# AdaLN modulation matmuls rewritten: weights stationary, sums written as columns into PSUM bank 6, row staging and turn step removed

A Trainium2 kernel in raw Bass, reviewed for correctness before it was run.

## The reference

~~~python
import jax, jax.numpy as jnp
from jax import lax
import numpy as np
D_MODEL = 1024
BATCH = 1
SEQ = 1024
DEPTH = 2
CTX_LEN = 256
GRID_W = 64
N_MIXERS = 3
EPS = 1e-6
CONV_WIDTH = 31
HEAD_DIM = 64
N_Q_HEADS = D_MODEL // HEAD_DIM
N_KV_HEADS = N_Q_HEADS // 4
Q_PER_KV = N_Q_HEADS // N_KV_HEADS
WINDOW = 128
ATTN_BLOCK = 128
ROPE_BASE = 10000.0
GMLP_CHUNK = 128
GMLP_WIDTH = 2 * D_MODEL
GMLP_GROUP_DIM = 128
GMLP_GROUPS = GMLP_WIDTH // GMLP_GROUP_DIM
FFN_DIM = 2816
FFN_CONV_WIDTH = 3
kernel_name = "hybrid_interleaved_conv_swa_gmlp_dit"
def rms_norm(x, g):
    xf = x.astype(jnp.float32)
    y = xf * lax.rsqrt(jnp.mean(xf * xf, axis=-1, keepdims=True) + EPS)
    return (y * g.astype(jnp.float32)).astype(x.dtype)
def layer_norm(x, g, b):
    xf = x.astype(jnp.float32)
    mu = jnp.mean(xf, axis=-1, keepdims=True)
    var = jnp.mean(jnp.square(xf - mu), axis=-1, keepdims=True)
    y = (xf - mu) * lax.rsqrt(var + EPS)
    return (y * g.astype(jnp.float32) + b.astype(jnp.float32)).astype(x.dtype)
def depthwise_conv(x, w, b):
    k = w.shape[0]
    half = (k - 1) // 2
    y = lax.conv_general_dilated(
        x, w[:, None, :].astype(x.dtype), window_strides=(1,), padding=[(half, half)],
        dimension_numbers=("NWC", "WIO", "NWC"), feature_group_count=x.shape[-1])
    return y + b
def axial_rope_tables(rows):
    row = jnp.repeat(jnp.arange(rows), GRID_W).astype(jnp.float32)
    col = jnp.tile(jnp.arange(GRID_W), rows).astype(jnp.float32)
    axis_dim = HEAD_DIM // 2
    inv_freq = ROPE_BASE ** (-jnp.arange(0, axis_dim, 2, dtype=jnp.float32) / axis_dim)
    ang_r = row[:, None] * inv_freq[None, :]
    ang_c = col[:, None] * inv_freq[None, :]
    ang = jnp.concatenate([ang_r, ang_r, ang_c, ang_c], axis=-1)
    return jnp.cos(ang), jnp.sin(ang)
def rotate_half(x):
    x1, x2 = jnp.split(x, 2, axis=-1)
    return jnp.concatenate([-x2, x1], axis=-1)
def apply_axial_rope(x, cos, sin):
    xr, xc = jnp.split(x, 2, axis=-1)
    rot = jnp.concatenate([rotate_half(xr), rotate_half(xc)], axis=-1)
    out = x * cos[None, :, None, :] + rot * sin[None, :, None, :]
    return out.astype(x.dtype)
def adaln_params(cond, w, b):
    mod = (jax.nn.silu(cond) @ w + b)[:, None, :]
    return jnp.split(mod, 6, axis=-1)
def conformer_conv(h, w_in, b_in, dw_w, dw_b, ln_g, ln_b, w_out, b_out):
    a, gt = jnp.split(h @ w_in + b_in, 2, axis=-1)
    z = a * jax.nn.sigmoid(gt)
    z = depthwise_conv(z, dw_w, dw_b)
    z = jax.nn.silu(layer_norm(z, ln_g, ln_b))
    return z @ w_out + b_out
def chunk_gmlp(h, w_in, b_in, ln_g, ln_b, w_s, b_s, w_out):
    bsz, length, _ = h.shape
    u, v = jnp.split(jax.nn.gelu(h @ w_in + b_in), 2, axis=-1)
    v = layer_norm(v, ln_g, ln_b)
    v = v.reshape(bsz, length // GMLP_CHUNK, GMLP_CHUNK, GMLP_GROUPS, GMLP_GROUP_DIM)
    s = jnp.einsum("gpq,bnqgc->bnpgc", w_s, v) + b_s.T[None, None, :, :, None]
    s = s.reshape(bsz, length, GMLP_WIDTH)
    return (u * s) @ w_out
def windowed_gqa(h, hc, w_qkv, sink, w_o, cos, sin, ctx_out):
    bsz, length, _ = h.shape
    n_ctx = hc.shape[1]
    nb = length // ATTN_BLOCK
    q_dim = N_Q_HEADS * HEAD_DIM
    kv_dim = N_KV_HEADS * HEAD_DIM
    scale = HEAD_DIM ** -0.5
    neg = jnp.float32(-1e30)
    q, k, v = jnp.split(h @ w_qkv, [q_dim, q_dim + kv_dim], axis=-1)
    q = apply_axial_rope(q.reshape(bsz, length, N_Q_HEADS, HEAD_DIM), cos, sin)
    k = apply_axial_rope(k.reshape(bsz, length, N_KV_HEADS, HEAD_DIM), cos, sin)
    v = v.reshape(bsz, length, N_KV_HEADS, HEAD_DIM)
    if ctx_out:
        qc, kc, vc = jnp.split(hc @ w_qkv, [q_dim, q_dim + kv_dim], axis=-1)
    else:
        kc, vc = jnp.split(hc @ w_qkv[:, q_dim:], 2, axis=-1)
    kc = kc.reshape(bsz, n_ctx, N_KV_HEADS, HEAD_DIM)
    vc = vc.reshape(bsz, n_ctx, N_KV_HEADS, HEAD_DIM)
    sink_f = sink.astype(jnp.float32).reshape(N_KV_HEADS, Q_PER_KV)
    pad = ((0, 0), (ATTN_BLOCK, ATTN_BLOCK), (0, 0), (0, 0))
    kp = jnp.pad(k, pad).reshape(bsz, nb + 2, ATTN_BLOCK, N_KV_HEADS, HEAD_DIM)
    vp = jnp.pad(v, pad).reshape(bsz, nb + 2, ATTN_BLOCK, N_KV_HEADS, HEAD_DIM)
    band = lambda t: jnp.concatenate([t[:, :-2], t[:, 1:-1], t[:, 2:]], axis=2)
    kw, vw = band(kp), band(vp)
    qb = q.reshape(bsz, nb, ATTN_BLOCK, N_KV_HEADS, Q_PER_KV, HEAD_DIM)
    s_win = jnp.einsum("bnqhgd,bnkhd->bnhgqk", qb, kw).astype(jnp.float32) * scale
    s_ctx = jnp.einsum("bnqhgd,bkhd->bnhgqk", qb, kc).astype(jnp.float32) * scale
    q_off = jnp.arange(ATTN_BLOCK)[:, None] + ATTN_BLOCK
    k_off = jnp.arange(3 * ATTN_BLOCK)[None, :]
    in_window = jnp.abs(q_off - k_off) <= WINDOW
    key_abs = (jnp.arange(nb)[:, None] - 1) * ATTN_BLOCK + jnp.arange(3 * ATTN_BLOCK)[None, :]
    valid = (key_abs >= 0) & (key_abs < length)
    mask = in_window[None] & valid[:, None, :]
    s_win = jnp.where(mask[None, :, None, None], s_win, neg)
    sk = sink_f[None, None, :, :, None, None]
    m = jnp.maximum(jnp.maximum(s_win.max(-1, keepdims=True), s_ctx.max(-1, keepdims=True)), sk)
    p_win = jnp.exp(s_win - m)
    p_ctx = jnp.exp(s_ctx - m)
    inv = 1.0 / (p_win.sum(-1, keepdims=True) + p_ctx.sum(-1, keepdims=True) + jnp.exp(sk - m))
    o = (jnp.einsum("bnhgqk,bnkhd->bnqhgd", p_win * inv, vw)
         + jnp.einsum("bnhgqk,bkhd->bnqhgd", p_ctx * inv, vc))
    y = o.astype(h.dtype).reshape(bsz, length, q_dim) @ w_o
    if not ctx_out:
        return y, None
    qc = qc.reshape(bsz, n_ctx, N_KV_HEADS, Q_PER_KV, HEAD_DIM)
    sc = jnp.einsum("bqhgd,bkhd->bhgqk", qc, kc).astype(jnp.float32) * scale
    skc = sink_f[None, :, :, None, None]
    mc = jnp.maximum(sc.max(-1, keepdims=True), skc)
    pc = jnp.exp(sc - mc)
    pc = pc / (pc.sum(-1, keepdims=True) + jnp.exp(skc - mc))
    oc = jnp.einsum("bhgqk,bkhd->bqhgd", pc, vc).astype(hc.dtype)
    yc = oc.reshape(bsz, n_ctx, q_dim) @ w_o
    return y, yc
def conv_ffn(h, w_up, conv_w, conv_b, w_down):
    z = depthwise_conv(h @ w_up, conv_w, conv_b)
    gate, val = jnp.split(z, 2, axis=-1)
    return (jax.nn.silu(gate) * val) @ w_down
def setup_inputs(seed: int = 0) -> dict:
    key = jax.random.key(seed)
    keys = jax.random.split(key, 32)
    ks = [keys[i] for i in range(32)]
    counter = [0]
    def nrm(shape, s):
        k = ks[counter[0]]
        counter[0] += 1
        return jax.random.normal(k, shape, jnp.float32) * s
    D = D_MODEL
    n_a = len(range(0, DEPTH, N_MIXERS))
    n_b = len(range(1, DEPTH, N_MIXERS))
    n_c = len(range(2, DEPTH, N_MIXERS))
    qkv_dim = (N_Q_HEADS + 2 * N_KV_HEADS) * HEAD_DIM
    return {
        "x": nrm((BATCH, SEQ, D), 1.0),
        "c": nrm((BATCH, D), 1.0),
        "ctx": nrm((BATCH, CTX_LEN, D), 1.0),
        "c_ctx": nrm((D,), 1.0),
        "ada_w": nrm((DEPTH, D, 6 * D), 0.5 * D ** -0.5),
        "ada_b": nrm((DEPTH, 6 * D), 0.02),
        "norm_g": 1.0 + nrm((DEPTH, 4, D), 0.02),
        "ffn_w_up": nrm((DEPTH, D, 2 * FFN_DIM), D ** -0.5),
        "ffn_conv_w": nrm((DEPTH, FFN_CONV_WIDTH, 2 * FFN_DIM), FFN_CONV_WIDTH ** -0.5),
        "ffn_conv_b": nrm((DEPTH, 2 * FFN_DIM), 0.02),
        "ffn_w_down": nrm((DEPTH, FFN_DIM, D), FFN_DIM ** -0.5),
        "cm_w_in": nrm((n_a, D, 2 * D), D ** -0.5),
        "cm_b_in": nrm((n_a, 2 * D), 0.02),
        "cm_dw_w": nrm((n_a, CONV_WIDTH, D), CONV_WIDTH ** -0.5),
        "cm_dw_b": nrm((n_a, D), 0.02),
        "cm_ln_g": 1.0 + nrm((n_a, D), 0.02),
        "cm_ln_b": nrm((n_a, D), 0.02),
        "cm_w_out": nrm((n_a, D, D), D ** -0.5),
        "cm_b_out": nrm((n_a, D), 0.02),
        "attn_w_qkv": nrm((n_b, D, qkv_dim), D ** -0.5),
        "attn_sink": nrm((n_b, N_Q_HEADS), 0.5),
        "attn_w_o": nrm((n_b, N_Q_HEADS * HEAD_DIM, D), D ** -0.5),
        "gm_w_in": nrm((n_c, D, 2 * GMLP_WIDTH), D ** -0.5),
        "gm_b_in": nrm((n_c, 2 * GMLP_WIDTH), 0.02),
        "gm_ln_g": 1.0 + nrm((n_c, GMLP_WIDTH), 0.02),
        "gm_ln_b": nrm((n_c, GMLP_WIDTH), 0.02),
        "gm_w_s": nrm((n_c, GMLP_GROUPS, GMLP_CHUNK, GMLP_CHUNK), GMLP_CHUNK ** -0.5),
        "gm_b_s": 1.0 + nrm((n_c, GMLP_GROUPS, GMLP_CHUNK), 0.02),
        "gm_w_out": nrm((n_c, GMLP_WIDTH, D), GMLP_WIDTH ** -0.5),
    }
def reference(x, c, ctx, c_ctx, ada_w, ada_b, norm_g, ffn_w_up, ffn_conv_w, ffn_conv_b, ffn_w_down,
              cm_w_in, cm_b_in, cm_dw_w, cm_dw_b, cm_ln_g, cm_ln_b, cm_w_out, cm_b_out,
              attn_w_qkv, attn_sink, attn_w_o,
              gm_w_in, gm_b_in, gm_ln_g, gm_ln_b, gm_w_s, gm_b_s, gm_w_out):
    length = x.shape[1]
    ROWS = length // GRID_W
    cos, sin = axial_rope_tables(ROWS)
    ctx_readers = [i for i in range(DEPTH) if i % N_MIXERS == 1]
    last_reader = max(ctx_readers) if ctx_readers else -1
    h, hc = x, ctx
    for i in range(DEPTH):
        kind, j = i % N_MIXERS, i // N_MIXERS
        use_ctx = i <= last_reader
        ctx_full = i < last_reader
        sh1, sc1, g1, sh2, sc2, g2 = adaln_params(c, ada_w[i], ada_b[i])
        a = rms_norm(h, norm_g[i, 0]) * (1.0 + sc1) + sh1
        if use_ctx:
            csh1, csc1, cg1, csh2, csc2, cg2 = adaln_params(c_ctx[None, :], ada_w[i], ada_b[i])
            ac = rms_norm(hc, norm_g[i, 0]) * (1.0 + csc1) + csh1
        if kind == 0:
            cm = (cm_w_in[j], cm_b_in[j], cm_dw_w[j], cm_dw_b[j], cm_ln_g[j], cm_ln_b[j], cm_w_out[j], cm_b_out[j])
            y = conformer_conv(a, *cm)
            yc = conformer_conv(ac, *cm) if ctx_full else None
        elif kind == 1:
            y, yc = windowed_gqa(a, ac, attn_w_qkv[j], attn_sink[j], attn_w_o[j], cos, sin, ctx_full)
        else:
            gm = (gm_w_in[j], gm_b_in[j], gm_ln_g[j], gm_ln_b[j], gm_w_s[j], gm_b_s[j], gm_w_out[j])
            y = chunk_gmlp(a, *gm)
            yc = chunk_gmlp(ac, *gm) if ctx_full else None
        h = h + g1 * rms_norm(y, norm_g[i, 1])
        f = conv_ffn(rms_norm(h, norm_g[i, 2]) * (1.0 + sc2) + sh2,
                     ffn_w_up[i], ffn_conv_w[i], ffn_conv_b[i], ffn_w_down[i])
        h = h + g2 * rms_norm(f, norm_g[i, 3])
        if ctx_full:
            hc = hc + cg1 * rms_norm(yc, norm_g[i, 1])
            fc = conv_ffn(rms_norm(hc, norm_g[i, 2]) * (1.0 + csc2) + csh2,
                          ffn_w_up[i], ffn_conv_w[i], ffn_conv_b[i], ffn_w_down[i])
            hc = hc + cg2 * rms_norm(fc, norm_g[i, 3])
    return h
_drawn_inputs = setup_inputs
def setup_inputs(seed=0):
    import zlib
    import numpy as np
    out = dict(_drawn_inputs(seed))
    spreads = {}
    factors = {'norm_g': 3.151,
     'ffn_conv_b': 5.347,
     'cm_b_in': 7.487,
     'cm_dw_b': 4.276,
     'cm_ln_g': 7.075,
     'cm_ln_b': 7.895,
     'cm_b_out': 4.562,
     'attn_sink': 64.0}
    for name, (base, spread) in spreads.items():
        noise = np.random.default_rng([zlib.crc32(name.encode()), seed]).standard_normal(out[name].shape)
        drawn = base * np.exp(spread * noise) if base else spread * noise
        out[name] = __import__('jax').numpy.asarray(drawn.astype(out[name].dtype))
    for name, factor in factors.items():
        out[name] = (out[name] * factor).astype(out[name].dtype)
    return out
~~~

## The kernel before

This version passed the check below.

Parts that the change does not touch are left out, as marked.

~~~python
from contextlib import ExitStack
import numpy as np
import concourse.bass as bass
from concourse import mybir
ALU = mybir.AluOpType
ACT = mybir.ActivationFunctionType
F32 = mybir.dt.float32
F32R = mybir.dt.float32r
BF16 = mybir.dt.bfloat16
AX_X = mybir.AxisListType.X
ds = bass.ds
P = 128
D = 1024
KT = D // P
LAT, CTX = 1024, 256
TOK = LAT + CTX
FFN = 2816
FT = FFN // P
CW = 31
PAD = CW // 2
N_EVEN, N_ODD = CW // 2 + 2, CW // 2
HD = 64
NQ, NKV = 16, 4
QPK = NQ // NKV
BLK = 128
NB = LAT // BLK
NEG = -1e30
EPS = 1e-6
GROUPS = [(0, 8), (8, 7), (15, 7)]
N_MOD = 48
ADA_FIRST = 8
ADA_PER = (3, 2)
assert ADA_FIRST + KT * sum(ADA_PER) == N_MOD
ZC = PAD + LAT + PAD + CTX + PAD
CC = LAT + PAD + CTX
LAG = 5
VEC = {}
# ... lines 38 to 45 left out
NV = _vec_layout()
# ... lines 47 to 52 left out
UNIT_AT, N_UNITS = stream_units()
def plan():
    A, B = dict(t0=0, n=640), dict(t0=640, n=640)
# ... lines 56 to 95 left out
    for x in ph:
        x.update(at)
        at["q"] += x.get("pairs", 0)
        at["s"] += steps.get(x["kind"], 0)
        at["n"] += x["kind"] in ("pre", "ln")
        if x["kind"] == "ffn":
            at["p"] += FT
# ... lines 103 to 107 left out
        if x["kind"] == "qkv":
            x["list"] = []
            for n in range(2 * x["pairs"]):
                at_unit = 2 * x["order"][n // 2] + n % 2
                kind = "kvqqqq"[at_unit // 2]
                latent = x["chunk"]["t0"] < LAT
                u = dict(kind=kind, tile=at_unit % 2 if at_unit < 4 else at_unit - 4, roped=latent and kind != "v",
                         r=at["r"], k=at["k"], v=at["v"], free=released[n % 2])
                if u["roped"]:
# ... lines 117 to 125 left out
                x["list"].append(u)
    return ph, at["q"]
def backbone(nc, xT, wstream, adastream, vec, consts, bconsts, rope, out):
    ph, n_pairs = plan()
    with ExitStack() as ctx:
        at = [(nc.sbuf_base + 31) // 32 * 32]
        def take(nbytes):
            a = at[0]
            at[0] += (nbytes + 31) // 32 * 32
            assert at[0] <= nc.sbuf_usable_end, at[0]
            return a
        def sb(name, shape, dt, offset):
            return nc.alloc_sbuf_tensor_at(name, shape, dt, offset=offset)
        h = sb("h", [P, KT, TOK], F32, take(KT * TOK * 4))
        rA, rZ, rY, rF, rW = (take(n) for n in (2 * KT * 644 * 4, KT * ZC * 4, KT * CC * 4, 4 * 2592, 6 * KT * P * 4))
        a_hi = sb("a_hi", [P, KT, 644], F32R, rA)
        a_lo = sb("a_lo", [P, KT, 644], F32R, rA + KT * 644 * 4)
        ada_first = sb("ada_first", [P, ADA_FIRST, KT, 2 * P], F32, rA)
        z = sb("z", [P, KT, ZC], F32, rZ)
        c = sb("c", [P, KT, CC], F32, rY)
        ada_slot = [[c[:, :, CC - 512:CC - 256], c[:, :, CC - 256:CC], z[:, :, 2 * PAD + LAT:2 * PAD + LAT + CTX]],
                    [z[:, :, 0:256], z[:, :, 256:512]]]
        assert 3 * PAD + 640 < 2 * PAD + LAT and CC - 512 >= 640 - PAD and 512 <= 640 - PAD
        z_hi = sb("z_hi", [P, 8, 640], F32R, rZ)
        z_lo = sb("z_lo", [P, 8, 640], F32R, rZ + 8 * 640 * 4)
        ug = sb("ug", [P, 648], F32, rF)
        uv = sb("uv", [P, 648], F32, rF + 2592)
        cg = sb("cg", [P, 640], F32, rF + 2 * 2592)
        cv = sb("cv", [P, 640], F32, rF + 2 * 2592 + 2560)
        dw_acc = sb("dw_acc", [P, CC - 640 + PAD], F32, rF + 2 * 2592)
        ada_row = sb("ada_row", [2, 2, 2 * P], F32, rF + 2 * 2592 + 2688)
        assert (CC - 640 + PAD) * 4 <= 2688 and 2 * 2592 + 2688 + 2048 <= 4 * 2592
        raw = sb("raw", [P, 2, KT, P], F32, rW)
        w_hi = sb("w_hi", [P, 2, KT, P], F32R, rW + 2 * KT * P * 4)
        w_lo = sb("w_lo", [P, 2, KT, P], F32R, rW + 4 * KT * P * 4)
        qs_hi = sb("qs_hi", [P, NQ, BLK], F32R, rA)
        qs_lo = sb("qs_lo", [P, NQ, BLK], F32R, rA + 8192)
        prob = [sb(f"prob{j}", [P, QPK, 5 * BLK], F32, rA + 16384 + 10240 * j) for j in range(2)]
        o_hi = sb("o_hi", [P, KT, 512], F32R, rA)
        o_lo = sb("o_lo", [P, KT, 512], F32R, rA + 16384)
        o32 = sb("o32", [P, KT, 512], F32, rZ)
        rb = [sb(f"rb{j}", [P, 512], F32, rZ + 2048 * j) for j in range(2)]
        tb = [sb(f"tb{j}", [P, 512], F32, rZ + 4096 + 2048 * j) for j in range(2)]
        qh = [sb(f"q{'AB'[j]}", [P, KT, 512], F32, rZ + 16384 * (j + 1)) for j in range(2)]
        o_out = [o32, qh[0]]
        ks = sb("ks", [P, NKV, TOK], F32R, rZ + 49152)
        v_sb = sb("v_sb", [P, TOK // BLK, NKV * HD], F32, rZ + 49152 + 20480)
        assert rZ + 49152 + 20480 + 10240 <= rF
        rope_sb = sb("rope_sb", [P, 2, LAT], F32, rF)
        pT = sb("pT", [P, 5, QPK * BLK], F32, rF)
        wide = {"y3": sb("y3", [P, KT, 640], F32, rZ), "t3": sb("t3", [P, KT, 640], F32, rZ + KT * 640 * 4),
                "y4": sb("y4", [P, KT, 644], F32, rY), "t4": sb("t4", [P, KT, 644], F32, rY + KT * 644 * 4),
                "yA": sb("yA", [P, KT, 512], F32, rZ + 49152), "qB": qh[1], "o32": o32}
        def wide_ap(name, w):
            if name[:2] == "c_":
                return c[:, :, CC - 640:CC] if name == "c_tail" else c[:, :, 0:w]
            return wide[name][:, :, 0:w]
        rms = sb("rms", [P, 644], F32, take(644 * 4))
        vec_sb = sb("vec_sb", [P, NV], F32, take(NV * 4))
        cst = sb("cst", [P, 3, P], F32, take(3 * P * 4))
        bcst = sb("bcst", [P, 3, P], BF16, take(3 * P * 2))
        silu_c = sb("silu_c", [P, KT, 2], F32, take(64))
        mod = [sb(f"mod{l}", [P, 2, 48], F32, take(384)) for l in range(2)]
        u_edge = sb("u_edge", [P, 2 * FT], F32, take(8 * FT))
        eps_t = sb("eps_t", [P, 1], F32, take(4))
        soft = sb("soft", [P, 5, 2, QPK], F32, take(160))
        ones, ident, rot = (cst[:, i, :] for i in range(3))
        b_ident, mask_left, mask_right = (bcst[:, i, :] for i in range(3))
        PS = ctx.enter_context(nc.psum_tensor("PS", [P, 8, 512], F32))
        def sem(name):
            return ctx.enter_context(nc.semaphore(name))
        loaded = [sem(f"loaded{j}") for j in range(2)]
        hi_ready, lo_ready = sem("hi_ready"), sem("lo_ready")
        unit_done, evacuated = sem("unit_done"), sem("evacuated")
        ada_begun = [sem(f"ada_begun{j}") for j in range(4)]
        ada_loaded = [sem(f"ada_loaded{j}") for j in range(3)]
        ada_used, mod_ready, cond_ready = sem("ada_used"), sem("mod_ready"), sem("cond_ready")
        row_ready, ada_turned = sem("row_ready"), sem("ada_turned")
        const_loaded, rope_loaded = sem("const_loaded"), sem("rope_loaded")
        h_loaded = [sem(f"h_loaded{n}") for n in range(2)]
        eps_set, pad_set = sem("eps_set"), sem("pad_set")
        norm_step = sem("norm_step")
        in_normed, in_modulated, in_hi, in_lo = sem("in_normed"), sem("in_modulated"), sem("in_hi"), sem("in_lo")
        glu_done, dw_even, dw_odd = sem("glu_done"), sem("dw_even"), sem("dw_odd")
        gate_conv, val_conv = sem("gate_conv"), sem("val_conv")
        silu_done, prod_done = sem("silu_done"), sem("prod_done")
        zh_done, zl_done, y_added = sem("zh_done"), sem("zl_done"), sem("y_added")
        rot_done, rope_step = sem("rot_done"), sem("rope_step")
        k_hi, k_lo = sem("k_hi"), sem("k_lo")
        v_turned, v_stored = sem("v_turned"), sem("v_stored")
        qs_cut, qs_ready = sem("qs_cut"), sem("qs_ready")
        scored, max_ready, neg_max = sem("scored"), sem("max_ready"), sem("neg_max")
        exp_done, sink_shifted, sink_done = sem("exp_done"), sem("sink_shifted"), sem("sink_done")
        den_ready, inv_ready, prob_scaled = sem("den_ready"), sem("inv_ready"), sem("prob_scaled")
        turned, pT_ready, pv_done, o_stored = sem("turned"), sem("pT_ready"), sem("pv_done"), sem("o_stored")
        o_hi_ready, o_lo_ready = sem("o_hi_ready"), sem("o_lo_ready")
        first_final, stored = sem("first_final"), sem("stored")
        def above_zero(value):
            return not isinstance(value, int) or value > 0
        def repeat(eng, n, body):
            body(0)
# ... lines 227 to 232 left out
                    body(i)
            else:
                repeat(eng, n, body)
        def first_of(i):
            return isinstance(i, int) and i == 0
        def col(name, n):
            return vec_sb[:, ds(VEC[name][0] + n, 1)]
        def two(ap2, w):
            return ap2.rearrange("p (a b) -> p a b", a=2)
        def slot(j, w):
            return PS[:, 2 * j:2 * j + 2, 0:w // 2]
        def ada_sums(tile, n):
            return PS[:, 5, ds(512 - 4 * N_MOD + 2 * tile, 2 * n)]
        def misc(w, bank=4):
            return PS[:, bank:bank + 2, 0:w // 2]
        def segments(t0, w):
            out = []
            if t0 < LAT:
                out.append((0, min(w, LAT - t0), 0))
            if t0 + w > LAT:
                out.append((max(0, LAT - t0), min(w, t0 + w - LAT), 1))
            return out
        def c_parts(t0, w):
            return [(t0 + o + (PAD if cond else 0), o, n) for o, n, cond in segments(t0, w)]
        def wide_rms(ap, w):
            return ap.unsqueeze(1).to_broadcast([P, KT, w])
        def attn_keys(n):
            window = [b for b in (n - 1, n, n + 1) if 0 <= b < NB]
            masks = {2 + i: (mask_left if b < n else mask_right) for i, b in enumerate(window) if b != n}
            return [LAT // BLK, LAT // BLK + 1] + window, masks
        block = ctx.enter_context(nc.Block())
        @block.sync
        def _(sp):
# ... lines 266 to 268 left out
            for j in range(4):
                n = ADA_FIRST // 4
                if j == 1:
                    sp.dma_start(h[:, :, 0:640], xT[:, :, 0:640]).then_inc(h_loaded[0], 16)
                sp.dma_start(ada_first[:, n * j:n * j + n], adastream[n * j:n * j + n].rearrange("g p k n -> p g k n")).then_inc(ada_begun[j], 16)
            for x in ph:
                if "pairs" not in x:
# ... lines 276 to 289 left out
        def _(pool):
            nc.gpsimd.memset(eps_t[:], EPS).then_inc(eps_set, 1)
            pool.wait_ge(ada_used, ADA_FIRST)
            for o in (0, PAD + LAT, 2 * PAD + LAT + CTX):
                last = nc.gpsimd.memset(z[:, :, o:o + PAD], 0.0)
            last.then_inc(pad_set, 1)
            for x in ph:
                if x["kind"] == "glu":
                    if x["chunk"]["t0"] == 0:
                        pool.wait_ge(in_lo, 4 * x["n"])
                    else:
                        pool.wait_ge(dw_even, N_EVEN * KT)
                        pool.wait_ge(mod_ready, 4)
                    def load(i, x=x, n=x["ada_per"], slots=ada_slot[x["chunk"]["t0"] > 0]):
                        for r in range(n):
                            if not first_of(i):
                                pool.wait_ge(ada_used, x["ada"] + n * (i - 1) + r + 1)
                            pool.dma_start(slots[r], adastream[x["ada"] + n * i + r]).then_inc(ada_loaded[r], 16)
                    repeat(pool, 8, load)
                if x["kind"] != "attn":
                    continue
                for g in range(16):
                    G = 16 * x["a"] + g
# ... lines 313 to 316 left out
                        nc.gpsimd.tensor_scalar(pr, pr, soft[:, 4, g % 2, hh:hh + 1], 1.0, ALU.mult,
                                                ALU.mult).then_inc(prob_scaled, 1)
        @block.scalar
        def _(act):
            A = nc.scalar.activation
            def split(q, j):
                if isinstance(q, int) and q >= n_pairs:
                    return
                act.wait_ge(loaded[j], 16 * q + 16)
                if above_zero(2 * q + j - 1):
                    act.wait_ge(unit_done, 2 * q + j - 1)
                A(w_hi[:, j], raw[:, j], ACT.Copy).then_inc(hi_ready, 1)
            def ada_rows_out(g):
                act.wait_ge(ada_used, g + 1)
                if above_zero(g - 1):
                    act.wait_ge(ada_turned, g - 1)
                A(ada_row[:, g % 2], PS[0:2, 6 + g % 2, 0:2 * P], ACT.Copy).then_inc(row_ready, 1)
            def squares(x, src, t):
                if above_zero(x["s"]):
                    act.wait_ge(norm_step, x["s"])
                if above_zero(x["n"]):
                    act.wait_ge(in_lo, 4 * x["n"])
                A(t, src, ACT.Square).then_inc(norm_step, 1)
            def root(s, w, bank=4):
                act.wait_ge(norm_step, s)
                A(two(rms[:, 0:w], w), misc(w, bank), ACT.Sqrt, bias=eps_t[:]).then_inc(norm_step, 1)
            def chunk_of(x):
                return x["chunk"]["t0"], x.get("w", x["chunk"]["n"])
            def pre_squares(x):
                t0, w = chunk_of(x)
# ... lines 347 to 349 left out
                if x["t"] == "c_tail":
                    act.wait_ge(ada_used, ADA_FIRST + KT * ADA_PER[0])
                if x["t"] == "o32" and x["r"]:
                    act.wait_ge(rope_step, 3 * x["r"])
# ... lines 354 to 358 left out
            def high_part(x, t, m):
                act.wait_ge(in_modulated, 4 * x["n"] + m + 1)
                A(a_hi[:, 2 * m:2 * m + 2, 0:t.shape[2]], t[:, 2 * m:2 * m + 2], ACT.Copy).then_inc(in_hi, 1)
            def pre_tiles(x, m):
                t0, w = chunk_of(x)
# ... lines 364 to 370 left out
                for k in (2 * m, 2 * m + 1):
                    for o, n, cnd in segments(t0, w):
                        md = mod[x["layer"]][:, cnd, 24 * x["which"]:24 * x["which"] + 24]
                        last = A(t[:, k, o:o + n], t[:, k, o:o + n], ACT.Identity, scale=md[:, 8 + k:9 + k], bias=md[:, k:k + 1])
                last.then_inc(in_modulated, 1)
# ... lines 376 to 391 left out
                act.dma_start(out[:, :, t0:t0 + w], h[:, :, t0:t0 + w]).then_inc(stored, 16)
            act.wait_ge(const_loaded, 48)
            act.wait_ge(eps_set, 1)
            cond = vec_sb[:, VEC["cond"][0]:VEC["cond"][0] + 16].rearrange("p (k a) -> p k a", a=2)
            A(silu_c[:], cond, ACT.Silu).then_inc(cond_ready, 1)
            for x in ph:
                if "hosted" in x:
                    continue
                kind, q0, s, ch = x["kind"], x["q"], x["s"], x.get("chunk")
                if kind in ("pre", "post", "ln"):
                    t0, w = ch["t0"], x.get("w", ch["n"])
                if kind == "pre":
                    if "mod" in x:
                        ada_rows_out(0)
                    pre_squares(x)
                    if "mod" in x:
                        for g in range(1, ADA_FIRST // 2):
                            ada_rows_out(g)
                    root(s + 5, w)
                    if "mod" in x:
                        for g in range(ADA_FIRST // 2, ADA_FIRST):
                            ada_rows_out(g)
                            if g == ADA_FIRST - 2:
                                split(0, 0)
                                split(0, 1)
                        act.dma_start(h[:, :, 640:TOK], xT[:, :, 640:TOK]).then_inc(h_loaded[1], 16)
                    for m in range(4):
                        pre_tiles(x, m)
                if kind == "post":
                    post_squares(x)
                    root(s + 5, w)
                    if "store" in x:
                        act.wait_ge(first_final, 3)
                        act.dma_start(out[:, 0:KT // 2, t0:t0 + w], h[:, 0:KT // 2, t0:t0 + w]).then_inc(stored, 16)
                        act.wait_ge(norm_step, s + 9)
                        act.dma_start(out[:, KT // 2:KT, t0:t0 + w], h[:, KT // 2:KT, t0:t0 + w]).then_inc(stored, 16)
                if kind == "ln":
# ... lines 429 to 440 left out
                        high_part(x, wide["t3"][:, :, 0:w], m)
                if kind == "glu":
                    def body(i, x=x):
                        q, g = x["q"] + i, x["g"] + i
                        if above_zero(g):
                            act.wait_ge(glu_done, g)
                        act.wait_ge(unit_done, 2 * q + 1)
                        A(two(ug[:, 0:640], 640), slot(0, 640), ACT.Identity, bias=col("cmb_in", i)).then_inc(evacuated, 1)
                        split(q + 1, 0)
                        act.wait_ge(unit_done, 2 * q + 2)
                        A(two(uv[:, 0:640], 640), slot(1, 640), ACT.Sigmoid, bias=col("cmb_in", 8 + i)).then_inc(evacuated, 1)
                        split(q + 1, 1)
                        for r in range(x["ada_per"]):
                            g = x["ada"] + x["ada_per"] * i + r
                            act.wait_ge(ada_used, g + 1)
                            act.wait_ge(ada_turned, g - 1 if r else g)
                            A(ada_row[:, r % 2], PS[0:2, 6 + r % 2, 0:2 * P], ACT.Copy).then_inc(row_ready, 1)
                    repeat(act, 8, body)
                if kind == "lin":
                    w = ch["n"]
                    y = wide_ap(x["y"], w)
                    head, stats = x.get("head"), x.get("stats")
                    def body(i, x=x, w=w, y=y):
                        q = x["q"] + i
                        for j in range(2):
                            if not (x["after_glu"] and first_of(i) and j == 0):
                                split(q + j, 1 - j)
                            if head and j == 0 and i == 0:
                                post_squares(head)
                            if head and j == 0 and i == 1:
                                root(head["s"] + 5, w)
                            act.wait_ge(unit_done, 2 * q + j + 1)
                            dst = y[:, ds(2 * i + j, 1), 0:w].rearrange("p o (a b) -> p (o a) b", a=2)
                            if x["units"] == "cm_out":
                                A(dst, slot(j, w), ACT.Identity, bias=col("b_out", 2 * i + j)).then_inc(evacuated, 1)
                            else:
                                A(dst, slot(j, w), ACT.Copy).then_inc(evacuated, 1)
                        if stats and i == 1:
                            ln_squares(stats)
                        if stats and i == 3:
                            root(stats["s"] + 11, w)
                    if x["units"] == "w_o":
                        act.wait_ge(o_stored, 64)
                        if x["half"]:
                            act.wait_ge(unit_done, 2 * q0)
                        A(o_hi[:], o_out[x["half"]][:], ACT.Copy).then_inc(o_hi_ready, 1)
                    repeat_or_unroll(act, 4, body, head or stats)
                if kind == "ffn":
# ... lines 489 to 491 left out
                    for gi, (f0, nf) in enumerate(GROUPS):
                        def zh(p, i):
                            act.wait_ge(prod_done, p + 1)
                            A(z_hi[:, ds(i, 1), 0:n_out], cv[:, 0:n_out].unsqueeze(1), ACT.Copy).then_inc(zh_done, 1)
                        def up(i, q=q, p=p, d=d):
                            q, p = q + i, p + i
                            split(q, 1)
                            if above_zero(3 * p):
                                act.wait_ge(gate_conv, 3 * p)
# ... lines 501 to 503 left out
                            act.wait_ge(unit_done, 2 * q + 1)
                            A(two(ug[:, 0:w], w), slot(0, w), ACT.Copy).then_inc(evacuated, 1)
                            if not first_of(i):
                                zh(p - 1, i - 1)
                            split(q + 1, 0)
                            if above_zero(3 * p):
                                act.wait_ge(val_conv, 3 * p)
                            act.wait_ge(unit_done, 2 * q + 2)
                            A(two(uv[:, 0:w], w), slot(1, w), ACT.Copy).then_inc(evacuated, 1)
                            act.wait_ge(gate_conv, 3 * p + 3)
                            A(cg[:, 0:n_out], cg[:, 0:n_out], ACT.Silu).then_inc(silu_done, 1)
# ... lines 515 to 521 left out
                        def down(i, q=q, p=p, d=d, gi=gi):
                            q = q + i
                            for j in range(2):
# ... lines 525 to 534 left out
                                else:
# ... lines 536 to 539 left out
                                    dst = two((ug, uv)[j][:, 0:n_out], n_out)
                                A(dst, slot(j, n_out), ACT.Copy).then_inc(evacuated, 1)
                            if tail and gi == 1 and i == 0:
                                pre_squares(tail)
# ... lines 544 to 553 left out
                if kind == "qkv":
# ... lines 555 to 559 left out
                    for i in range(x["pairs"]):
                        q = q0 + i
                        for j in range(2):
# ... lines 563 to 578 left out
                            act.wait_ge(unit_done, 2 * q + j + 1)
                            A(two(rb[j][:, 0:w], w), slot(j, w), ACT.Copy).then_inc(evacuated, 1)
                        for j in range(2):
                            u = x["list"][2 * i + j]
                            g = 2 * u["tile"]
                            if u["kind"] == "k":
# ... lines 585 to 590 left out
                                A(ks[64:128, g + 1, t0:t0 + w], src[64:128, 0:w], ACT.Copy)
                                A(ks[0:64, g + 1, t0:t0 + w], src[64:128, 0:w], ACT.Copy).then_inc(k_hi, 1)
                            if u["kind"] == "v":
                                act.wait_ge(v_turned, u["v"] + 1)
                                A(v_sb[:, t0 // BLK:(t0 + w) // BLK, u["tile"] * P:(u["tile"] + 1) * P],
                                  PS[:, 6 + j, 0:w].rearrange("p (a b) -> p a b", b=P), ACT.Copy).then_inc(v_stored, 1)
                if kind == "attn":
                    a0, half = x["a"], x["half"]
                    def cut(g, part):
# ... lines 600 to 609 left out
                        A(qs_hi[dh:dh + 64, 4 * kv + part // 2:4 * kv + 4:2, :], qh[half][sh:sh + 64, 2 * kv:2 * kv + 2, cb:cb + BLK],
                          ACT.Copy, scale=HD ** -0.5).then_inc(qs_cut, 1)
                    for g in range(3):
                        for part in range(4):
                            cut(g, part)
                    for n in range(64 + LAG):
                        g, hh, m = n // QPK, n % QPK, n - LAG
                        if m >= 0:
# ... lines 618 to 623 left out
                            A(pT[:, 0:nk, m % QPK * BLK:(m % QPK + 1) * BLK],
                              PS[:, 4:6, :].rearrange("p a b -> p (a b)")[:, 0:nk * BLK].rearrange("p (a b) -> p a b", b=BLK),
                              ACT.Copy).then_inc(pT_ready, 1)
                        if n < 64:
                            N = 64 * a0 + n
                            w = len(attn_keys(4 * half + g // 4)[0]) * BLK
                            act.wait_ge(neg_max, N + 1)
                            if above_zero(N - 7):
                                act.wait_ge(turned, N - 7)
                            A(prob[g % 2][:, hh, 0:w], PS[:, 2 * (hh % 2):2 * (hh % 2) + 2, :].rearrange("p a b -> p (a b)")[:, 0:w],
                              ACT.Exp, bias=soft[:, 1, g % 2, hh:hh + 1], accum_out=soft[:, 2, g % 2, hh:hh + 1]).then_inc(exp_done, 1)
                            if hh == QPK - 1:
# ... lines 636 to 641 left out
        def _(dve):
            TT, TS, STT = nc.vector.tensor_tensor, nc.vector.tensor_scalar, nc.vector.scalar_tensor_tensor
            def split(q, j):
                if isinstance(q, int) and q >= n_pairs:
                    return
                dve.wait_ge(hi_ready, 2 * q + j + 1)
                TT(w_lo[:, j], raw[:, j], w_hi[:, j].bitcast(F32), ALU.subtract).then_inc(lo_ready, 1)
            def sum_tiles(s, t):
                for i, n in enumerate((4, 2, 1)):
                    dve.wait_ge(norm_step, s + i)
                    TT(t[:, 0:n], t[:, 0:n], t[:, n:2 * n], ALU.add).then_inc(norm_step, 1)
            def invert(s, w):
                dve.wait_ge(norm_step, s)
                nc.vector.reciprocal(rms[:, 0:w], rms[:, 0:w]).then_inc(norm_step, 1)
            def modulation(x):
                l, f0, f1, ready = x["layer"], x["first"], x["last"], x["ready"]
                at_b, at_g = VEC[f"ada_b{l}"][0], VEC["norm_g"][0] + 32 * l
                dve.wait_ge(ada_turned, x["used"])
                for cnd in range(2):
                    sums = ada_sums(N_MOD * l + f0, f1 - f0).rearrange("p (f a) -> p a f", a=2)[:, cnd, :]
                    last = TT(mod[l][:, cnd, f0:f1], sums, vec_sb[:, at_b + f0:at_b + f1], ALU.add)
                last.then_inc(mod_ready, 1)
                dve.wait_ge(mod_ready, ready + 1)
                for cnd in range(2):
                    for which in range(2):
                        m = mod[l][:, cnd, 24 * which:24 * which + 24]
                        g = at_g + 16 * which
                        if f0 <= 24 * which + 8 < f1:
                            last = STT(m[:, 8:16], m[:, 8:16], 1.0, vec_sb[:, g:g + 8], ALU.add, ALU.mult)
                        if f0 <= 24 * which + 16 < f1:
# ... lines 672 to 719 left out
            for x in ph:
# ... lines 721 to 917 left out
                if kind == "qkv":
# ... lines 919 to 922 left out
                    for i in range(x["pairs"]):
# ... lines 924 to 926 left out
                        for j in range(2):
# ... lines 928 to 930 left out
                            if u["roped"]:
# ... lines 932 to 939 left out
                                dve.wait_ge(rope_step, r3 + 1)
                                TT(rb[j][:, 0:w], PS[:, 4 + j, 0:w], rope_sb[:, 1, t0:t0 + w], ALU.mult).then_inc(rope_step, 1)
                                dve.wait_ge(rope_step, r3 + 2)
                                dst = tb[j][:, 0:w] if u["kind"] == "k" else qh[t0 // 512][:, u["tile"], 0:w]
# ... lines 944 to 958 left out
                if kind == "attn":
# ... lines 960 to 971 left out
                    for n in range(64 + LAG + 3):
                        g, hh, H = n // QPK, n % QPK, (n - LAG - 4) // 2
                        if H >= 0 and (n - LAG) % 2 == 0:
                            tile, cb = H // 2 % 4 * 2 + H % 2, H // 8 * BLK
                            dve.wait_ge(pv_done, 32 * a0 + H + 1)
                            nc.vector.tensor_copy(o_out[half][0:64, tile, cb:cb + BLK], PS[0:64, 6 + H % 2, 0:BLK])
                            nc.vector.tensor_copy(o_out[half][64:128, tile, cb:cb + BLK], PS[0:64, 6 + H % 2, BLK:2 * BLK]).then_inc(o_stored, 1)
                        if n < 64:
                            N, G = 64 * a0 + n, 16 * a0 + g
# ... lines 981 to 984 left out
                            nc.vector.reduce_max(soft[:, 0, g % 2, hh:hh + 1],
                                                 PS[:, 2 * (hh % 2):2 * (hh % 2) + 2, :].rearrange("p a b -> p (a b)")[:, 0:w],
                                                 AX_X).then_inc(max_ready, 1)
                            dve.wait_ge(max_ready, N + 1)
# ... lines 989 to 1011 left out
        def _(pe):
            MM = nc.tensor.matmul
            def unit(q, j, hi, lo, w, tiles, before_last=None):
# ... lines 1015 to 1018 left out
                for k in range(tiles):
                    if k == tiles - 1 and before_last:
                        before_last()
                    for p_, (wt, mv) in enumerate(((w_hi, hi), (w_hi, lo), (w_lo, hi))):
                        for m in range(2):
                            last = MM(PS[:, 2 * j + m, 0:n], wt[:, j, k, :], mv[:, k, m * n:(m + 1) * n],
                                      start=(k == 0 and p_ == 0), stop=(k == tiles - 1 and p_ == 2))
                last.then_inc(unit_done, 1)
            def average(s, t0_ap, w, bank=4):
                pe.wait_ge(norm_step, s)
                n = w // 2
                for m in range(2):
                    last = MM(PS[:, bank + m, 0:n], ones, t0_ap[:, m * n:(m + 1) * n], start=True, stop=True)
                last.then_inc(norm_step, 1)
            def ada_rows(g, weights, b):
                for k in range(KT):
                    last = MM(PS[0:2, 6 + b, 0:2 * P], silu_c[:, k, :], weights[:, k, :], start=(k == 0), stop=(k == KT - 1))
                last.then_inc(ada_used, 1)
            def ada_turn(g, b):
                pe.wait_ge(row_ready, g + 1)
                for r in range(2):
                    last = MM(ada_sums(2 * g + r, 1), ada_row[:, b, r * P:(r + 1) * P], ident[0:2, 0:2], start=True, stop=True)
                last.then_inc(ada_turned, 1)
            pe.wait_ge(const_loaded, 48)
            pe.wait_ge(cond_ready, 1)
            for x in ph:
                if "hosted" in x:
                    continue
                kind, q0, s, ch = x["kind"], x["q"], x["s"], x.get("chunk")
                if kind in ("pre", "post", "ln"):
                    t0, w = ch["t0"], x.get("w", ch["n"])
                if kind == "ada":
                    for g in range(ADA_FIRST):
                        if g % 2 == 0:
                            pe.wait_ge(ada_begun[g // 2], 16)
                        if above_zero(g - 1):
                            pe.wait_ge(row_ready, g - 1)
                        ada_rows(g, ada_first[:, g], g % 2)
                        if g == ADA_FIRST // 2:
                            pe.wait_ge(norm_step, x["pre"]["s"] + 6)
                        if g:
                            ada_turn(g - 1, (g - 1) % 2)
                        if g == ADA_FIRST // 2 - 1:
                            average(x["pre"]["s"] + 4, wide_ap(x["pre"]["t"], x["pre"]["w"])[:, 0], x["pre"]["w"])
                    ada_turn(ADA_FIRST - 1, (ADA_FIRST - 1) % 2)
                if kind in ("pre", "post") and "mod" not in x:
                    average(s + 4, wide_ap(x["t"], w)[:, 0], w)
                if kind == "ln" and "stats_hosted" not in x:
                    average(s + 3, wide["t3"][:, 0], w)
                    average(s + 10, wide["t3"][:, 0], w)
                if kind in ("glu", "ffn", "qkv"):
                    pe.wait_ge(in_lo, 4 * x["n"])
                if kind == "glu":
                    def body(i, x=x):
                        for j in range(2):
                            unit(x["q"] + i, j, a_hi, a_lo, 640, KT)
                        for r, slot_r in enumerate(ada_slot[x["chunk"]["t0"] > 0]):
                            before = KT if x["chunk"]["t0"] > 0 else 0
                            pe.wait_ge(ada_loaded[r], 16 * (i + 1 + before))
                            g = x["ada"] + x["ada_per"] * i + r
                            if r > 1:
                                pe.wait_ge(row_ready, g - 1)
                            ada_rows(g, slot_r, r % 2)
                            if r:
                                ada_turn(g - 1, (r - 1) % 2)
                        ada_turn(x["ada"] + x["ada_per"] * (i + 1) - 1, (x["ada_per"] - 1) % 2)
                    repeat(pe, 8, body)
                if kind == "lin":
                    if x["units"] == "cm_out":
                        pe.wait_ge(in_lo, 4 * x["n"])
                    else:
                        pe.wait_ge(o_lo_ready, x["half"] + 1)
                    hi, lo = (a_hi, a_lo) if x["units"] == "cm_out" else (o_hi, o_lo)
                    head, stats = x.get("head"), x.get("stats")
                    def body(i, x=x, hi=hi, lo=lo, w=ch["n"]):
                        if stats and i == 1:
                            average(stats["s"] + 3, wide["t3"][:, 0], w)
                        if stats and i == 3:
# ... lines 1097 to 1124 left out
                if kind == "qkv":
                    w, t0 = ch["n"], ch["t0"]
                    head = x.get("head")
                    for i in range(x["pairs"]):
# ... lines 1129 to 1133 left out
                        for j in range(2):
                            u = x["list"][2 * i + j]
                            pe.wait_ge(evacuated, 2 * q + j + 1)
                            if u["roped"]:
                                if above_zero(3 * (u["r"] - 1)):
                                    pe.wait_ge(rope_step, 3 * (u["r"] - 1))
                                MM(PS[:, 4 + j, 0:w], rot, rb[j][:, 0:w], start=True, stop=True).then_inc(rot_done, 1)
                            if u["kind"] == "v":
                                if above_zero(u["v"] - 1):
# ... lines 1143 to 1224 left out
def kernel(**inputs):
# ... lines 1226 to 1264 left out
    args = [nc.dram_tensor(k, v.shape, mybir.dt.from_np(v.dtype), kind="ExternalInput").ap() for k, v in arrays.items()]
    out = nc.dram_tensor("out", (P, KT, LAT), F32, kind="ExternalOutput").ap()
# ... lines 1267 to 1271 left out
~~~

## The change

The modulation vectors were computed as two rows per weight group, copied out of PSUM by ScalarE, and turned into columns by a second matmul. The new form makes each 128-column weight block the stationary operand and streams the two condition columns of `silu_c`, so the result lands directly in the column layout that `modulation` reads. This removes the `ada_row` buffer, the semaphores `row_ready` and `ada_turned`, and the ScalarE copies out of PSUM for the modulation. The sums move to bank 6, away from the norm averages in banks 4 and 5.

~~~diff
--- before.py
+++ after.py
@@ -152,10 +152,9 @@
         uv = sb("uv", [P, 648], F32, rF + 2592)
         cg = sb("cg", [P, 640], F32, rF + 2 * 2592)
         cv = sb("cv", [P, 640], F32, rF + 2 * 2592 + 2560)
         dw_acc = sb("dw_acc", [P, CC - 640 + PAD], F32, rF + 2 * 2592)
-        ada_row = sb("ada_row", [2, 2, 2 * P], F32, rF + 2 * 2592 + 2688)
-        assert (CC - 640 + PAD) * 4 <= 2688 and 2 * 2592 + 2688 + 2048 <= 4 * 2592
+        assert (CC - 640 + PAD) * 4 <= 2 * 2592
         raw = sb("raw", [P, 2, KT, P], F32, rW)
         w_hi = sb("w_hi", [P, 2, KT, P], F32R, rW + 2 * KT * P * 4)
         w_lo = sb("w_lo", [P, 2, KT, P], F32R, rW + 4 * KT * P * 4)
         qs_hi = sb("qs_hi", [P, NQ, BLK], F32R, rA)
@@ -199,9 +198,8 @@
         unit_done, evacuated = sem("unit_done"), sem("evacuated")
         ada_begun = [sem(f"ada_begun{j}") for j in range(4)]
         ada_loaded = [sem(f"ada_loaded{j}") for j in range(3)]
         ada_used, mod_ready, cond_ready = sem("ada_used"), sem("mod_ready"), sem("cond_ready")
-        row_ready, ada_turned = sem("row_ready"), sem("ada_turned")
         const_loaded, rope_loaded = sem("const_loaded"), sem("rope_loaded")
         h_loaded = [sem(f"h_loaded{n}") for n in range(2)]
         eps_set, pad_set = sem("eps_set"), sem("pad_set")
         norm_step = sem("norm_step")
@@ -241,9 +239,9 @@
             return ap2.rearrange("p (a b) -> p a b", a=2)
         def slot(j, w):
             return PS[:, 2 * j:2 * j + 2, 0:w // 2]
         def ada_sums(tile, n):
-            return PS[:, 5, ds(512 - 4 * N_MOD + 2 * tile, 2 * n)]
+            return PS[:, 6, ds(512 - 4 * N_MOD + 2 * tile, 2 * n)]
         def misc(w, bank=4):
             return PS[:, bank:bank + 2, 0:w // 2]
         def segments(t0, w):
             out = []
@@ -325,13 +323,8 @@
                 act.wait_ge(loaded[j], 16 * q + 16)
                 if above_zero(2 * q + j - 1):
                     act.wait_ge(unit_done, 2 * q + j - 1)
                 A(w_hi[:, j], raw[:, j], ACT.Copy).then_inc(hi_ready, 1)
-            def ada_rows_out(g):
-                act.wait_ge(ada_used, g + 1)
-                if above_zero(g - 1):
-                    act.wait_ge(ada_turned, g - 1)
-                A(ada_row[:, g % 2], PS[0:2, 6 + g % 2, 0:2 * P], ACT.Copy).then_inc(row_ready, 1)
             def squares(x, src, t):
                 if above_zero(x["s"]):
                     act.wait_ge(norm_step, x["s"])
                 if above_zero(x["n"]):
@@ -400,21 +393,13 @@
                 kind, q0, s, ch = x["kind"], x["q"], x["s"], x.get("chunk")
                 if kind in ("pre", "post", "ln"):
                     t0, w = ch["t0"], x.get("w", ch["n"])
                 if kind == "pre":
-                    if "mod" in x:
-                        ada_rows_out(0)
                     pre_squares(x)
-                    if "mod" in x:
-                        for g in range(1, ADA_FIRST // 2):
-                            ada_rows_out(g)
                     root(s + 5, w)
                     if "mod" in x:
-                        for g in range(ADA_FIRST // 2, ADA_FIRST):
-                            ada_rows_out(g)
-                            if g == ADA_FIRST - 2:
-                                split(0, 0)
-                                split(0, 1)
+                        split(0, 0)
+                        split(0, 1)
                         act.dma_start(h[:, :, 640:TOK], xT[:, :, 640:TOK]).then_inc(h_loaded[1], 16)
                     for m in range(4):
                         pre_tiles(x, m)
                 if kind == "post":
@@ -449,13 +434,8 @@
                         split(q + 1, 0)
                         act.wait_ge(unit_done, 2 * q + 2)
                         A(two(uv[:, 0:640], 640), slot(1, 640), ACT.Sigmoid, bias=col("cmb_in", 8 + i)).then_inc(evacuated, 1)
                         split(q + 1, 1)
-                        for r in range(x["ada_per"]):
-                            g = x["ada"] + x["ada_per"] * i + r
-                            act.wait_ge(ada_used, g + 1)
-                            act.wait_ge(ada_turned, g - 1 if r else g)
-                            A(ada_row[:, r % 2], PS[0:2, 6 + r % 2, 0:2 * P], ACT.Copy).then_inc(row_ready, 1)
                     repeat(act, 8, body)
                 if kind == "lin":
                     w = ch["n"]
                     y = wide_ap(x["y"], w)
@@ -655,9 +635,9 @@
                 nc.vector.reciprocal(rms[:, 0:w], rms[:, 0:w]).then_inc(norm_step, 1)
             def modulation(x):
                 l, f0, f1, ready = x["layer"], x["first"], x["last"], x["ready"]
                 at_b, at_g = VEC[f"ada_b{l}"][0], VEC["norm_g"][0] + 32 * l
-                dve.wait_ge(ada_turned, x["used"])
+                dve.wait_ge(ada_used, x["used"])
                 for cnd in range(2):
                     sums = ada_sums(N_MOD * l + f0, f1 - f0).rearrange("p (f a) -> p a f", a=2)[:, cnd, :]
                     last = TT(mod[l][:, cnd, f0:f1], sums, vec_sb[:, at_b + f0:at_b + f1], ALU.add)
                 last.then_inc(mod_ready, 1)
@@ -1029,17 +1009,14 @@
                 n = w // 2
                 for m in range(2):
                     last = MM(PS[:, bank + m, 0:n], ones, t0_ap[:, m * n:(m + 1) * n], start=True, stop=True)
                 last.then_inc(norm_step, 1)
-            def ada_rows(g, weights, b):
-                for k in range(KT):
-                    last = MM(PS[0:2, 6 + b, 0:2 * P], silu_c[:, k, :], weights[:, k, :], start=(k == 0), stop=(k == KT - 1))
+            def ada_columns(g, weights):
+                for r in range(2):
+                    for k in range(KT):
+                        last = MM(ada_sums(2 * g + r, 1), weights[:, k, r * P:(r + 1) * P], silu_c[:, k, :],
+                                  start=(k == 0), stop=(k == KT - 1))
                 last.then_inc(ada_used, 1)
-            def ada_turn(g, b):
-                pe.wait_ge(row_ready, g + 1)
-                for r in range(2):
-                    last = MM(ada_sums(2 * g + r, 1), ada_row[:, b, r * P:(r + 1) * P], ident[0:2, 0:2], start=True, stop=True)
-                last.then_inc(ada_turned, 1)
             pe.wait_ge(const_loaded, 48)
             pe.wait_ge(cond_ready, 1)
             for x in ph:
                 if "hosted" in x:
@@ -1050,18 +1027,11 @@
                 if kind == "ada":
                     for g in range(ADA_FIRST):
                         if g % 2 == 0:
                             pe.wait_ge(ada_begun[g // 2], 16)
-                        if above_zero(g - 1):
-                            pe.wait_ge(row_ready, g - 1)
-                        ada_rows(g, ada_first[:, g], g % 2)
-                        if g == ADA_FIRST // 2:
-                            pe.wait_ge(norm_step, x["pre"]["s"] + 6)
-                        if g:
-                            ada_turn(g - 1, (g - 1) % 2)
+                        ada_columns(g, ada_first[:, g])
                         if g == ADA_FIRST // 2 - 1:
                             average(x["pre"]["s"] + 4, wide_ap(x["pre"]["t"], x["pre"]["w"])[:, 0], x["pre"]["w"])
-                    ada_turn(ADA_FIRST - 1, (ADA_FIRST - 1) % 2)
                 if kind in ("pre", "post") and "mod" not in x:
                     average(s + 4, wide_ap(x["t"], w)[:, 0], w)
                 if kind == "ln" and "stats_hosted" not in x:
                     average(s + 3, wide["t3"][:, 0], w)
@@ -1075,14 +1045,9 @@
                         for r, slot_r in enumerate(ada_slot[x["chunk"]["t0"] > 0]):
                             before = KT if x["chunk"]["t0"] > 0 else 0
                             pe.wait_ge(ada_loaded[r], 16 * (i + 1 + before))
                             g = x["ada"] + x["ada_per"] * i + r
-                            if r > 1:
-                                pe.wait_ge(row_ready, g - 1)
-                            ada_rows(g, slot_r, r % 2)
-                            if r:
-                                ada_turn(g - 1, (r - 1) % 2)
-                        ada_turn(x["ada"] + x["ada_per"] * (i + 1) - 1, (x["ada_per"] - 1) % 2)
+                            ada_columns(g, slot_r)
                     repeat(pe, 8, body)
                 if kind == "lin":
                     if x["units"] == "cm_out":
                         pe.wait_ge(in_lo, 4 * x["n"])
~~~

## The check

The check is the build for the chip, then a run in the instruction-level simulator with its race detector on. The run must end, and the outputs must be finite and agree with the reference within bounds. The ways it can end:

A. it passes
B. a data race: two accesses to the same memory (SBUF, PSUM or DRAM) that nothing orders, a PSUM bank conflict among them
C. a semaphore race: a wait that different increments can meet, or an increment or clear that is not ordered with a wait and can change what the wait sees
D. deadlock or hang: instructions wait on each other for ever, whether the build finds the cycle, the simulator stops, or the run times out
E. NaN or inf turns up in an output or on the way
F. wrong values: finite, but they differ from the reference by more than the check allows
G. a read of memory that was never written or still holds another tile's data, or an access out of bounds
H. the build refuses the kernel: no space, an operand or instruction that the hardware rules do not allow, or a check of the builder such as low-precision accumulation
I. the chip stops the program with an error

## The review, before the run

**Layout and values.** `MM(ada_sums(2 * g + r, 1), weights[:, k, r * P:(r + 1) * P], silu_c[:, k, :], ...)` gives out[m, n] = Σ w[k, m]·silu[k, n], shape [128, 2]. The old turn through `ident[0:2, 0:2]` produced the same layout. All operands are fp32 and K is 128. Columns run from 320 to 320 + 2·95 + 2 = 512, inside one bank.

**Accumulation in a shared bank.** The Trainium skill's PSUM page says a starting matmul clears written-bits over the whole bank for its quadrants, but not the data. Each (g, r) group issues its eight matmuls back to back on PE, so no other start falls inside an open group. Finished columns keep their data, as they did in bank 5.

**Counts.** `ada_used` rises once per group: 8, then 8 + 24 = 32, then 32 + 16 = 48. `ada_turned` had the same totals, so `x["used"]` still fits. The increment sits on the last matmul of r = 1, after both halves of the weights are read. Pool's reload wait, `x["ada"] + n * (i - 1) + r + 1`, therefore still protects each slot. PE alone increments this semaphore.

**Bank 6, PE writes against DVE reads.**
- First modulation: the next PE write is in the first glu, behind `pe.wait_ge(in_lo, 4 * x["n"])`. That needs tiles modulated with `mod`, so it follows the DVE read.
- Second modulation: the second glu's columns wait for `ada_loaded[r]` at 16·(i + 9). Those DMAs follow `pool.wait_ge(mod_ready, 4)`. At two increments per modulation, that is the end of the second one.
- Last modulation: later visible users of bank 6 are the v turns and the PV products, which come after layer 1's modulated input. Visible averages use the default banks 4 and 5.

**Removed PE wait on `norm_step` s+6.** It kept the turns out of bank 5 while ScalarE's `root` read it. Nothing in the ada phase writes bank 5 after the average now. The next average waits for later `norm_step` values, so it follows `root`.

**Lost ScalarE waits on `ada_used`.** This deserves the least trust, because they also ordered buffer reuse.
- `ada_first` takes 65536 bytes, all of rA (41216) and 24320 bytes of rZ. ScalarE's `a_hi` writes no longer wait on `ada_used` directly. They follow the Identity pass that uses `mod`, which DVE wrote after `ada_used` ≥ 8. Pool's pad memsets wait explicitly.
- The `c_tail` squares have their own `act.wait_ge(ada_used, ADA_FIRST + KT * ADA_PER[0])`.
- After the second glu, `t3` overlays part of `z[:, :, 0:512]`, the second set of slots. The first norm write there appears to be DVE's. The removed ScalarE copies came after that glu's evacuations, so DVE's ordering most likely never rested on them. It must come from a DVE wait, such as the last modulation, now at `ada_used` 48. The phase order is not visible, so this stays the main residual risk.

**PE no longer paced by `row_ready`.** `unit` is shared with lin and ffn, which have no ada groups. Its slot and weight protection must therefore be its own (`evacuated`, `lo_ready`). ScalarE's `split` still waits on `unit_done`.

**Deadlock.** PE blocks at g = 3 for `norm_step` s+4. ScalarE now goes straight to the squares, and DVE sums without needing later ada groups. The splits for q = 0 wait only on `loaded`. In glu, PE drops a dependence on ScalarE and gains none.

**Build.** The dynamic column address was already used by the turn matmuls; now 48 or 32 matmuls per loop body use it, a small register-pressure risk. No visible reference to a removed name remains. `dw_acc` needs 670·4 = 2680 bytes of 5184.

**Numerics.** The fp32 sum over the same eight k blocks is kept and one matmul pass disappears.

A 0.81, B 0.08, C 0.01, D 0.02, E 0.01, F 0.02, G 0.01, H 0.03, I 0.01

Forecast: A.

## The result

The version passed the check. It also gave the right result on a Trainium2 chip.

## Why

No run with a part left out is shown, so the pass and the correct chip run are the evidence. The mechanisms below come from the printed lines.

**Two sums built next to each other in one bank.** `ada_columns` loops over `r` outside and `k` inside, with `start=(k == 0)`. The Trainium skill's PSUM page says a starting matmul clears written-bits over the whole bank in its quadrants and leaves the data. The clear for `r = 1` therefore falls after the eighth matmul of `r = 0`, when that column pair no longer needs its bits. With `k` outside and `r` inside, the start of `r = 1` would clear the bits of `r = 0` after one term. On a chip the next matmul would then overwrite, and every even tile would lose its first k block without an error (not run).

**The move to bank 6.** During the first phase, `average` writes banks 4 and 5 at g = 3, and ScalarE's `root` reads both while PE goes on with groups 4 to 7. The old code put the turns in bank 5 and held PE with a wait on `norm_step` at s+6. The change drops that wait and writes `PS[:, 6, ...]`, so PE and ScalarE use different banks there. Dropping the wait but keeping bank 5 would have left a PE write and a ScalarE read of one bank unordered (not run). Bank 6 was free there because the row results that used banks 6 and 7 are gone.

**Completion.** `modulation` now waits on `ada_used`. The increment follows both passes of the `r` loop, so it comes once per group and after both halves: 8, then 8 + 24 = 32, then 32 + 16 = 48. The removed `ada_turned` had the same totals, which is why `x["used"]` could stay. An increment inside the `r` loop would have reached 8 after four groups. Pool's `pool.wait_ge(ada_used, ADA_FIRST)` would then have let the pad memsets into `z` while `ada_first`, which covers its first 24320 bytes, was still being read (not run).

**PE writes against DVE reads in bank 6.** The first glu starts behind `pe.wait_ge(in_lo, 4 * x["n"])`, which comes after modulated tiles. The second glu's columns need `ada_loaded[r]` at 16·(i + 9), and those loads follow `pool.wait_ge(mod_ready, 4)`. At two increments per modulation, that wait covers the second one.

**Weight slots.** Pool reloads a slot only after `ada_used` has counted the group that read it. The squares into `c_tail`, which covers `c` slots of the first glu, have their own wait for 8 + 24 = 32.

**Layout.** With the weight block stationary and `silu_c[:, k, :]` moving, the output is 128 rows by two condition columns. The old turn through `ident[0:2, 0:2]` produced the same. The columns run from 320 to 512 and stay inside the bank.

**Not settled.** What orders the first write over `z[:, :, 0:512]` after the second glu lies in lines left out, as do the waits inside `unit`. The clean race check shows that some order exists, but not which line gives it.

## On a chip

The PSUM page says written-bits persist between kernels and are all set straight after runtime start. By the code, each column group begins with `start=(k == 0)` and so does not depend on that state, and the chip run shown gave the right result. How the unpaced PE stream behaves under other timings on the chip rests on the clean race check.

## The review in hindsight

The forecast was right. The deciding step was to treat each removed wait as something that might also have protected another buffer, and to look for what replaced it. That was done for `norm_step` s+6, for `row_ready` and for ScalarE's `ada_used` waits. The statement that each (g, r) group "issues its eight matmuls back to back on PE" settled the accumulation question, and the totals 8, 32 and 48 settled the new use of `ada_used`.

One place in particular was closed by likelihood and not by a line: "The first norm write there appears to be DVE's." The review said so and named it the main residual risk, which was fair, since the phase order and the DVE lines are left out. The review could have said more directly that the move to bank 6 is what makes it safe to drop the `norm_step` wait. It argued that nothing in the ada phase writes bank 5 after the average and that the next average follows `root`, which amounts to the same.

## What to carry to other kernels

When a staging step and its semaphores are removed, list every wait that goes with it and ask what else that wait held back: a bank another engine was reading, a slot to be reloaded, or a buffer overlaid later. When one semaphore takes over from another, compare totals per phase and check that the increment follows the last read of the whole group. When several accumulation groups share a PSUM bank, finish one before the next start, because a start clears the written-bits of the whole bank in its quadrants.
